# A change to a kernel

A Trainium2 kernel in raw Bass. Each change is traced through the code before it is run; then its result is given, and at the end why.

## The inputs

From the reference program:

~~~python
D_MODEL = 1024
BATCH = 1
SEQ = 1024
DEPTH = 1
HEAD_DIM = 64
NSA_HEADS = 4
NSA_KV_HEADS = 1
NSA_GROUP = NSA_HEADS // NSA_KV_HEADS
CMP_BLOCK = 32
CMP_STRIDE = 16
SEL_BLOCK = 32
SEL_TOPK = 4
WINDOW = 512
FORCE_SCORE = 1.0e4
S5_WIDTH = 256
S5_GROUP = 16
S5_GROUPS = S5_WIDTH // S5_GROUP
S5_STATE = 64
SB_HEADS = 4
D_FF = 2048
CONV_WIDTH = 3
Q_BLOCK = 128
NORM_EPS = 1e-6
NEG_INF = -1e30
N_BRANCHES = 3
NSA_Q = NSA_HEADS * HEAD_DIM
NSA_KV = NSA_KV_HEADS * HEAD_DIM
SB_WIDTH = SB_HEADS * HEAD_DIM
OFF_NSA_Q = 0
OFF_CMP = OFF_NSA_Q + NSA_Q
OFF_SEL = OFF_CMP + 2 * NSA_KV
OFF_WIN = OFF_SEL + 2 * NSA_KV
OFF_NSA_G = OFF_WIN + 2 * NSA_KV
OFF_S5 = OFF_NSA_G + NSA_HEADS * 3
OFF_SB = OFF_S5 + S5_WIDTH
OFF_MG = OFF_SB + 3 * SB_WIDTH
IN_COLS = OFF_MG + N_BRANCHES * D_MODEL
kernel_name = 'hybrid_nsa_s5_stickbreak_convffn'
~~~

The reference program's inputs, by name, type and shape:

~~~text
x: float32 [1, 1024, 1024]
norm_mix: float32 [1, 1024]
w_in: float32 [1, 1024, 4748]
nsa_q_gain: float32 [1, 64]
nsa_k_gain: float32 [1, 3, 64]
cmp_pe: float32 [1, 32, 64]
cmp_wk: float32 [1, 1, 32, 64, 64]
cmp_wv: float32 [1, 1, 32, 64, 64]
s5_a_re: float32 [1, 16, 64]
s5_a_im: float32 [1, 16, 64]
s5_log_dt: float32 [1, 16]
s5_b_re: float32 [1, 16, 64, 16]
s5_b_im: float32 [1, 16, 64, 16]
s5_c_re: float32 [1, 16, 16, 64]
s5_c_im: float32 [1, 16, 16, 64]
s5_d: float32 [1, 16, 16]
s5_w_glu: float32 [1, 256, 256]
w_br_nsa: float32 [1, 256, 1024]
w_br_s5: float32 [1, 256, 1024]
w_br_sb: float32 [1, 256, 1024]
w_out: float32 [1, 1024, 1024]
norm_ffn: float32 [1, 1024]
w_up: float32 [1, 1024, 4096]
conv_w: float32 [1, 3, 4096]
conv_b: float32 [1, 4096]
w_down: float32 [1, 2048, 1024]
~~~

## The kernel

This version passes the check below. Parts that the changes do not touch are left out, as marked.

~~~python
from contextlib import ExitStack
import concourse.bass as bass
from concourse import mybir
F32 = mybir.dt.float32
F32R = mybir.dt.float32r
BF16 = mybir.dt.bfloat16
I32 = mybir.dt.int32
ALU = mybir.AluOpType
ACT = mybir.ActivationFunctionType
AX = mybir.AxisListType
P = 128
D = 1024
L = 1024
KC = D // P
TB = L // P
HALF = 512
HD = 64
NH = 4
N_CMP = (L - 32) // 16 + 1
N_SEL = L // 32
TOPK = 4
FF = 2048
S5_CHUNK = 8
EPS = 1e-6
NEG = -1e30
FORCE = 1e4
SLOPES = [2.0 ** (-8.0 * (h + 1) / NH) for h in range(NH)]
SCALE = HD ** -0.5
GELU = ACT.Gelu_apprx_tanh
TWO_PI = 6.283185307179586
PI_A = 6.28125
PI_B = 0.0019350051879882812
PI_C = 3.0199159819567e-07
MAGIC = 12582912.0
OFF_Q, OFF_CMP, OFF_SEL, OFF_G, OFF_S5 = 0, 256, 384, 640, 652
OFF_SB, OFF_MG = 908, 1676
# ... lines 37 to 48 stand in the diff
PANELS += [("merge", (0, j)) for j in range(8)]
P_OUT = len(PANELS)
PANELS += [("out", (g, i)) for g in range(2) for i in range(4)]
# ... lines 52 to 60 stand in the diff
    ctx = ExitStack()
    with ctx:
        def sb(name, shape, dt=F32, at=ctx):
            return at.enter_context(nc.sbuf_tensor(name, shape, dt))
        def sem(name):
            return ctx.enter_context(nc.semaphore(name))
        ps = ctx.enter_context(nc.psum_tensor("ps", [P, 8, HALF], F32))
        hTh = sb("hTh", [P, KC, L], F32R)
        hTl = sb("hTl", [P, KC, L], F32R)
        raw = sb("raw", [P, 2, SLOT])
        wh = sb("wh", [P, 2, SLOT], F32R)
        wl = sb("wl", [P, 2, SLOT], F32R)
        zero1 = sb("zero1", [P, 1])
        ident = sb("ident", [P, P])
        ident16 = sb("ident16", [P, P], BF16)
        upper = sb("upper", [P, P])
        minus1 = sb("minus1", [P, P])
        strict = sb("strict", [P, P])
        diag_mask = sb("diag_mask", [P, P], BF16)
        edge_mask = sb("edge_mask", [P, P], BF16)
        diag_maskT = sb("diag_maskT", [P, P], BF16)
        edge_maskT = sb("edge_maskT", [P, P], BF16)
        cmp_mask = sb("cmp_mask", [P, TB, N_CMP], BF16)
        cmp_ok = sb("cmp_ok", [P, N_CMP])
        sel_m = sb("sel_m", [P, TB, N_SEL], BF16)
        sel_a = sb("sel_a", [P, TB, N_SEL], BF16)
        gain1 = sb("gain1", [P, KC])
        gain2 = sb("gain2", [P, KC])
        qgain = sb("qgain", [P, HD])
        kgain = sb("kgain", [P, 3, HD])
        peT = sb("peT", [P, 32])
        convw = sb("convw", [P, 3, 32])
        convb = sb("convb", [P, 32])
        rowss = sb("rowss", [P, 3, TB])
        gates = sb("gates", [P, TB, 12])
        small = sb("small", [P, 512])
        mix = ExitStack()
# ... lines 98 to 126 left out
        e_pow = [work0[:, 1024 * r:1024 * (r + 1)].rearrange("p (i m c) -> p i m c", i=8, m=8) for r in range(2)]
        x_st = [work0[:, 1024 * r:1024 * (r + 1)].rearrange("p (i j) -> p i j", i=8) for r in range(2)]
        c_pow = [work0[:, 2048 + 1024 * r:3072 + 1024 * r].rearrange("p (i m c) -> p i m c", i=8, m=8) for r in range(2)]
        mflat = mixT[:, :, :].rearrange("p a n -> p (a n)")
        mt = [mflat[:, 1024 * r:1024 * (r + 1)] for r in range(2)]
        dt4 = [mflat[:, 512 * r:512 * (r + 1)] for r in range(4)]
        def a3(o, n):
            return arena3[:, o:o + n]
        cT = [a3(0, 256), a3(256, 256)]
        cpack = [a3(512, 256), a3(768, 256)]
        b_bar = [a3(1024, 128), a3(1152, 128)]
        c_own = [a3(1280, 128), a3(1408, 128)]
        p_rev = [a3(1536 + 64 * i, 64).rearrange("p (i m) -> p i m", i=8) for i in range(2)]
        p_nat = [a3(1664 + 64 * i, 64).rearrange("p (i m) -> p i m", i=8) for i in range(2)]
        g_lag = a3(1792, 256)
        tab = [a3(2048 + 1024 * r, 1024).rearrange("p (i j) -> p i j", i=8) for r in range(2)]
        btmp = [a3(2048 + 128 * i, 128) for i in range(4)]
        craw = [a3(2560, 128), a3(2688, 128)]
        braw = [a3(2816, 128), a3(2944, 128)]
        def sm(i, n=8):
            return small[:, 8 * i:8 * i + n]
        def er(k, ri):
            return small[:, 352 + 80 * ri + 8 * k:360 + 80 * ri + 8 * k]
        a_pow = [[sm(27 + 2 * k), sm(28 + 2 * k)] for k in range(3)]
        mag8 = sm(33)
        row_even = small[:, 204:208]
        row_mask = small[:, 280:282]
        qS = arena1[:, 0:2048].rearrange("p (a n) -> p a n", a=2)
        kS = arena1[:, 2048:4096].rearrange("p (a n) -> p a n", a=2)
        vS = arena1[:, 4096:6144].rearrange("p (a n) -> p a n", a=8)
        work = [a3(512 * i, 512) for i in range(8)]
        zl, sp, lacc, wt = work[0:2], work[2:4], work[4:6], work[6:8]
        UNITS = [(h, q) for h2 in (0, 2) for q in range(2) for h in (h2, h2 + 1)]
        STEPS = []
        for g, (h, q) in enumerate(UNITS):
            for kb in range(4 * q + 3, -1, -1):
# ... lines 163 to 170 stand in the diff
        sq_tmp = arena1[:, 4096:6144]
        cmp_in = arena1[:, 0:32 * N_CMP].rearrange("p (l n) -> p l n", l=32)
        cmp_w = arena1[:, 2016:4064].rearrange("p (l e) -> p l e", l=32)
        q_tok = arena2[:, :].rearrange("p (t c) -> p t c", t=TB)
        kv_tok = a3(0, 2048).rearrange("p (t c) -> p t c", t=TB)
        kvcT = a3(2048, 1024)
        kcmpT, vcmp = a3(3072, 64), a3(3136, 64)
        NB = NH * N_CMP
        pcmp = arena2[:, 0:4 * NB].rearrange("p (n h c) -> p n h c", n=4, h=NH)
        pcT = [arena2[:, 1024:1536], arena2[:, 1536:2048]]
        wn = [arena2[:, 512 * i:512 * i + 512] for i in range(4)]
        php = a3(3200, 264).rearrange("p (n c) -> p n c", n=4)
        imp = a3(3464, 128).rearrange("p (n c) -> p n c", n=4)
        top8, tomark = a3(3592, 32), a3(3624, 32).rearrange("p (n c) -> p n c", n=4)
        mbias = a3(3656, 128).rearrange("p (n c) -> p n c", n=4)
        stat = [a3(3784 + 128 * i, 128).rearrange("p (h c) -> p h c", h=NH) for i in range(2)]
        score = small[:, 164:308].rearrange("p (n c) -> p n c", n=4)
        repl = small[:, 308:452].rearrange("p (n c) -> p n c", n=4)
        pmax = small[:, 452:468].rearrange("p (g h b) -> p g h b", g=2, h=NH)
        cmax, csum, rden, coef = small[:, 468:484], small[:, 484:500], small[:, 500:504], small[:, 504:508]
        gateT = merged[0:12, 6, :]
        kcn, kcsq = a3(3656, HD)[0:N_CMP], a3(3720, HD)[0:N_CMP]
        oacc = mixT[:, :, :].rearrange("p c l -> p (c l)").rearrange("p (n x) -> p n x", n=TB)
        th_s5, th_nsa = merged[:, 7, :], kvcT
        sems = {}
        def S(name):
            if name not in sems:
                sems[name] = sem(name)
            return sems[name]
        def n_prod(kind, arg):
            if kind == "col":
                return 2
            if kind == "row":
                return 1 if arg[1] == 0 else 4
            if kind == "gates":
                return 2
            if kind == "merge":
                return 4
            return 8 if arg[1] == 3 else 1
        def n_elem(kind):
            return {"col": 1024, "row": 1024, "gates": 96, "merge": 1280, "out": 1024}[kind]
        prod_after, n = [], 0
        for kind, arg in PANELS:
# ... lines 214 to 218 left out
        for p, (kind, arg) in enumerate(PANELS):
            per_slot[p % 2] += 32 if kind == "merge" else 16
# ... lines 221 to 278 left out
        def _(eng):
# ... lines 280 to 298 left out
            for p, (kind, arg) in enumerate(PANELS):
                if p >= 2:
                    eng.wait_ge(S("w_split"), p - 1)
# ... lines 302 to 305 left out
                                  w_in[0, :, arg:arg + P].rearrange("(k p) n -> p k n", p=P)).then_inc(landing, 16)
                elif kind == "row":
                    c0, i = arg
                    eng.dma_start(dst[:, 0:1024].rearrange("p (k n) -> p k n", k=4),
                                  w_in[0, i * 512:(i + 1) * 512, c0:c0 + 256].rearrange("(k p) n -> p k n", p=P)
                                  ).then_inc(landing, 16)
                elif kind == "gates":
                    eng.dma_start(dst[:, 0:96].rearrange("p (k n) -> p k n", k=KC),
                                  w_in[0, :, arg:arg + 12].rearrange("(k p) n -> p k n", p=P)).then_inc(landing, 16)
                elif kind == "merge":
                    b, j = arg
                    c0 = OFF_MG + b * D + j * P
                    eng.dma_start(dst[:, 0:1024].rearrange("p (k n) -> p k n", k=KC),
                                  w_in[0, :, c0:c0 + P].rearrange("(k p) n -> p k n", p=P)).then_inc(landing, 16)
                    eng.dma_start(dst[:, 1024:1280].rearrange("p (k n) -> p k n", k=2),
                                  w_mix[b][0, :, j * P:(j + 1) * P].rearrange("(k p) n -> p k n", p=P)
                                  ).then_inc(landing, 16)
                else:
                    g, i = arg
                    eng.dma_start(dst[:, 0:1024].rearrange("p (k n) -> p k n", k=2),
                                  w_out[0, i * 256:(i + 1) * 256, g * HALF:(g + 1) * HALF]
                                  .rearrange("(k p) n -> p k n", p=P)).then_inc(landing, 16)
                if p == 1:
                    load_x(range(4, TB))
                if p == 3:
                    load_constants()
                if p == 6:
                    eng.wait_ge(S("lag_read"), 1)
                    for m in range(S5_CHUNK):
                        eng.dma_start(lag_dram[:, :, S5_CHUNK - 1 - m, :],
                                      g_lag[16 * m:16 * m + 16, :].rearrange("p (g x) -> p g x", g=16)
                                      ).then_inc(S("lag_out"), 16)
                if p == 7:
                    eng.wait_ge(S("lag_out"), 16 * S5_CHUNK)
                    eng.wait_ge(S("toep_zero"), 1)
                    for r in range(S5_CHUNK):
# ... lines 342 to 348 stand in the diff
                    eng.wait_ge(S("pv_done"), NS)
                    eng.dma_start(cmp_w[0:HD], cmp_wk[0, 0].rearrange("l d e -> d l e")).then_inc(S("cmpw_in"), 16)
                    eng.dma_start(cmp_w[HD:P], cmp_wv[0, 0].rearrange("l d e -> d l e")).then_inc(S("cmpw_in"), 16)
                if p == P_OUT + 1:
                    eng.wait_ge(S("mT_lo"), KC)
                    for hf in range(2):
                        eng.dma_start(merged[:, 4 * hf:4 * hf + 4, :],
                                      x[0, hf * HALF:(hf + 1) * HALF, :].rearrange("(t p) d -> p t d", p=P)
                                      ).then_inc(S("x_again"), 16)
            def load_up(j, k):
                eng.dma_start(raw[:, k, 0:1024].rearrange("p (k n) -> p k n", k=KC),
                              w_up[0, :, bass.ds(j * P + k * FF, P)].rearrange("(k p) n -> p k n", p=P)
                              ).then_inc(S(f"up_in{k}"), 16)
            for k in range(2):
                eng.wait_ge(S("w_split"), NP - 1 + k)
                load_up(0, k)
            eng.wait_ge(S("x2_part"), 16)
            for hf in range(2):
                eng.dma_start(x2_dram[hf * HALF:(hf + 1) * HALF, :].rearrange("(t p) d -> p t d", p=P),
                              merged[:, 4 * hf:4 * hf + 4, :]).then_inc(S("x2_saved"), 16)
            with eng.Fori(1, 16) as j:
                for k in range(2):
                    eng.wait_ge(S("up_split"), 2 * j + (k - 1))
                    load_up(j, k)
            for d in range(16):
                g, i = d // 8, d % 8
                if d < 2:
                    eng.wait_ge(S("up_split"), 31 + d)
                else:
                    eng.wait_ge(S("dn_split"), d - 1)
                eng.dma_start(raw[:, d % 2, 0:1024].rearrange("p (k n) -> p k n", k=2),
                              w_down[0, i * 256:(i + 1) * 256, g * HALF:(g + 1) * HALF]
                              .rearrange("(k p) n -> p k n", p=P)).then_inc(S(f"dn_in{d % 2}"), 16)
                if d == 3:
                    eng.wait_ge(S("act_done"), 16)
                    eng.wait_ge(S("x2_saved"), 32)
# ... lines 385 to 395 left out
        def _(eng):
# ... lines 397 to 413 left out
                eng.wait_ge(s_in, v_in)
                eng.tensor_tensor(wh[:, p, 0:n], raw[:, p, 0:n], zero1[:, 0:1].broadcast_to((P, n)),
                                  ALU.add).then_inc(s_hi[0], 1)
                eng.wait_ge(*s_hi)
                eng.tensor_tensor(wl[:, p, 0:n], raw[:, p, 0:n], wh[:, p, 0:n].bitcast(F32),
                                  ALU.subtract).then_inc(s_lo, 1)
            def split_panel(p):
                if p >= 2:
                    eng.wait_ge(S("prod"), prod_after[p - 2] + (p == 2))
                split(p % 2, n_elem(PANELS[p][0]), S(f"w_in{p % 2}"), landed[p], (S("w_hi"), p + 1), S("w_split"))
            split_panel(0)
            split_panel(1)
            then(eng.memset(upper[:, :], -1.0))
            select(upper[:, :], [[-1, P]], ALU.is_ge, 0.0, 0, 1)
            then(eng.memset(strict[:, :], 1.0))
            select(strict[:, :], [[1, P]], ALU.is_gt, 0.0, 0, -1)
            then(eng.memset(minus1[:, :], -1.0))
            then(eng.memset(diag_mask[:, :], 0.0))
            select(diag_mask[:, :], [[-1, P]], ALU.is_ge, NEG, 0, 1)
            then(eng.memset(edge_mask[:, :], 0.0))
            select(edge_mask[:, :], [[1, P]], ALU.is_gt, NEG, 0, -1)
            then(eng.memset(diag_maskT[:, :], 0.0))
            select(diag_maskT[:, :], [[1, P]], ALU.is_ge, NEG, 0, -1)
            then(eng.memset(edge_maskT[:, :], 0.0))
            select(edge_maskT[:, :], [[-1, P]], ALU.is_gt, NEG, 0, 1)
            then(eng.memset(cmp_mask[:, :, :], 0.0))
            select(cmp_mask[:, :, :], [[P, TB], [-16, N_CMP]], ALU.is_ge, NEG, -31, 1)
            then(eng.memset(cmp_ok[:, :], 1.0))
            select(cmp_ok[:, :], [[-16, N_CMP]], ALU.is_ge, 0.0, -31, 1)
            then(eng.memset(sel_m[:, :, :], 1.0))
            select(sel_m[:, :, :], [[P, TB], [-32, N_SEL]], ALU.is_ge, 0.0, -32, 1)
            then(eng.memset(sel_m[:, :, 0:1], 0.0))
            then(eng.memset(sel_a[:, :, :], 0.0))
            select(sel_a[:, :, :], [[P, TB], [-32, N_SEL]], ALU.is_ge, FORCE, -32, 1)
            select(sel_a[:, :, :], [[P, TB], [-32, N_SEL]], ALU.is_ge, -1.0, 0, 1)
            eng.memset(sel_a[:, :, 0:1], FORCE).then_inc(S("consts"), 1)
# ... lines 450 to 459 stand in the diff
            select(kwinT[64:96, :], [[0, L]], ALU.not_equal, 1.0, -1, 1)
            then(eng.iota(kselT[64:65, :], pattern=[[1, L]], base=0, channel_multiplier=0,
                          allow_small_or_imprecise_dtypes=True))
            then(eng.iota(kwinT[64:65, :], pattern=[[1, L]], base=0, channel_multiplier=0,
                          allow_small_or_imprecise_dtypes=True))
            then(eng.memset(kselT[96:P, :], 1.0))
            select(kselT[96:P, :], [[1, L]], ALU.is_ge, 0.0, 0, -32)
            select(kselT[96:P, :], [[-1, L]], ALU.is_ge, 0.0, 31, 32)
            then(eng.memset(php, 0.0))
            for i in range(4):
                then(eng.memset(score[:, :, 32 + i:33 + i], -2.0 - i))
                then(eng.memset(tomark[:, :, 4 + i:5 + i], -2.0 - i))
            for i in range(2):
                then(eng.memset(stat[i], 0.0))
                for h in range(NH):
                    then(eng.memset(stat[i][:, h, 0:1], SLOPES[h]))
            eng.wait_ge(S("kT_ps"), 4)
            then(eng.memset(kv_tok[:, :, 128:129], 1.0))
            then(eng.memset(kv_tok[:, :, 191:192], 1.0))
            then(eng.iota(kcmpT[64:65, 0:N_CMP], pattern=[[16, N_CMP]], base=31, channel_multiplier=0,
                          allow_small_or_imprecise_dtypes=True))
            eng.wait_ge(S("cmp_done"), 2)
            then(eng.memset(qT[64:P, :, :, :], 0.0))
            for h in range(NH):
# ... lines 484 to 490 stand in the diff
                split(k, 1024, S(f"up_in{k}"), 16, (S("up_hi"), k + 1), S("up_split"))
            with eng.Fori(1, 16) as j:
                for k in range(2):
                    eng.wait_ge(S("up_done"), 2 * j + (k - 1))
                    split(k, 1024, S(f"up_in{k}"), 16 * j + 16, (S("up_hi"), 2 * j + (k + 1)), S("up_split"))
            for d in range(16):
                if d < 2:
                    eng.wait_ge(S("up_done"), 31 + d)
                else:
                    dn_consumed(eng, d - 2)
                split(d % 2, 1024, S(f"dn_in{d % 2}"), 16 * (d // 2 + 1), (S("dn_hi"), d + 1), S("dn_split"))
        @block.tensor
        def _(eng):
            mm = eng.matmul
            def mm3(out_, ah, al, bh, bl, first, last):
                mm(out_, ah, bh, start=first, stop=False, skip_group_check=True)
                mm(out_, ah, bl, start=False, stop=False, skip_group_check=True)
                return mm(out_, al, bh, start=False, stop=last, skip_group_check=True)
            def norm_transposes(tag, hf):
                eng.wait_ge(S("ident_ready"), 1)
                for c in range(KC):
                    g = hf * KC + c
                    if g >= 8:
                        eng.wait_ge(S(tag + "lo"), g - 3)
                    elif tag == "n2":
                        eng.wait_ge(S("x2_part"), TB + g + 1)
                    for k in range(4):
                        t = 4 * hf + k
                        eng.wait_ge(S(tag + "xn"), t + 1)
                        ins = eng.transpose(ps[:, n_bank(g), k * P:(k + 1) * P],
                                            xn[t % 6][:, c * P:(c + 1) * P], ident[:, :])
                    ins.then_inc(S(tag + "ps"), 1)
            def panel_ready(p):
                eng.wait_ge(S("w_split"), p + 1)
            def col_half(p, hf, bank, part=None):
                s = p % 2
# ... lines 527 to 552 left out
            def merge_piece(q, piece):
                p = merge_panel(q)
                s = p % 2
                b0 = 4 if q < 6 else 0
                if piece < 2:
                    panel_ready(p)
                    if q == 0:
                        eng.wait_ge(S("glu_sig"), 4)
                    else:
                        eng.wait_ge(S("th_done"), 2 * (q - 1) + piece + 1)
                    col_half(p, piece, b0 + piece)
                    return
                if q % 8 == 0:
                    eng.wait_ge(S("br_ready"), 2 * (q // 8 + 1))
                for hf in range(2):
                    if q == 0:
                        eng.wait_ge(S("glu_sig"), 4)
                    elif q == 16:
                        eng.wait_ge(S("br_read"), 32)
                        eng.wait_ge(S("on_read"), 2 * TB)
                    else:
                        eng.wait_ge(S("br_read"), 2 * (q - 1) + hf + 1)
                    for k in range(2):
                        w = slice(1024 + k * P, 1024 + (k + 1) * P)
                        t = slice(hf * HALF, (hf + 1) * HALF)
                        ins = mm3(ps[:, b0 + 2 + hf, :], wh[:, s, w], wl[:, s, w], br_h[:, k, t], br_l[:, k, t],
                                  k == 0, k == 1)
                    ins.then_inc(S("prod"), 1)
# ... lines 581 to 698 left out
                    eng.wait_ge(S("w_exp"), c - 2)
                mm(ps[:, c % 3, c0:HALF], kS[r, h // 2, kb * P:(kb + 1) * P],
                   qS[r, h // 2, q * HALF + c0:(q + 1) * HALF], start=True, stop=True).then_inc(S("z_ready"), 1)
            def sb_r(c):
                g, h, q, kb, c0, first, last = STEPS[c]
                eng.wait_ge(S("sp_ready"), c + 1)
                ins = mm(ps[:, c % 3, c0:HALF], upper[:, :], sp[c % 2][:, c0:HALF],
                         start=False, stop=True, skip_group_check=True)
                if not first:
                    eng.wait_ge(S("lacc_ready"), c - g)
                    k = (4 * q + 3 - kb) % 2
                    ins = mm(ps[:, c % 3, c0:HALF], minus1[:, :], lacc[k][:, c0:HALF],
                             start=False, stop=True, skip_group_check=True)
                ins.then_inc(S("r_ready"), 1)
            def sb_pv(c):
                g, h, q, kb, c0, first, last = STEPS[c]
                eng.wait_ge(S("w_ready"), c + 1)
                if first and g >= 2:
                    eng.wait_ge(S("o_read"), g - 1)
                mm(ps[64 * (h % 2):64 * (h % 2) + 64, 3, c0:HALF], vS[:, kb, h * HD:(h + 1) * HD],
                   wt[c % 2][:, c0:HALF], start=first, stop=last, skip_group_check=True).then_inc(S("pv_done"), 1)
            eng.wait_ge(S("consts"), 1)
            for c in range(0, NS + 4, 2):
                for i in (c, c + 1):
                    if i < NS:
                        sb_z(i)
                if 1 <= c <= NS:
                    sb_r(c - 1)
                for i in (c - 3, c - 2):
                    if 0 <= i < NS:
                        sb_pv(i)
                if c < NS:
                    sb_r(c)
                if c == S5_OUT:
                    s5_outputs()
                if c == S5_Y:
# ... lines 735 to 745 stand in the diff
                eng.wait_ge(S("w_exp"), NS)
                col_half(p, hf, hf)
            def q_bank(b):
                if b < 2:
                    eng.wait_ge(S("main_free"), 17 + b)
                else:
                    eng.wait_ge(S("o_read"), 8)
            row_panels(p + 1, q_bank)
            row_panels(p + 3, lambda b: eng.wait_ge(S("main_free"), 19 + b))
            panel_ready(p + 5)
            for hf in range(2):
                eng.wait_ge(S("main_free"), 23 + hf)
                for kc in range(KC):
                    w = slice(kc * 12, kc * 12 + 12)
                    t = slice(hf * HALF, (hf + 1) * HALF)
# ... lines 761 to 767 stand in the diff
            for tb in range(TB):
                ins = eng.transpose(ps[:, 0, tb * 12:tb * 12 + 12], gateT[:, tb * P:(tb + 1) * P], ident[0:12, 0:12])
            ins.then_inc(S("gate_ps"), 1)
            eng.wait_ge(S("k_normed"), 1)
            eng.wait_ge(S("br_read"), 12)
            for b in range(4):
                for k in range(4):
                    t, c0 = 4 * (b % 2) + k, 128 * (b // 2)
                    ins = eng.transpose(ps[0:HD, 4 + b, k * P:(k + 1) * P], kv_tok[:, t, c0:c0 + HD], ident[:, :])
                ins.then_inc(S("kT_ps"), 1)
            eng.wait_ge(S("cmpw_in"), 32)
            eng.wait_ge(S("cmp_in"), 1)
            for b in range(2):
                r = slice(64 * b, 64 * b + 64)
                if b == 0:
                    eng.wait_ge(S("gates_ready"), 1)
                else:
                    eng.wait_ge(S("main_free"), 24)
                for l in range(32):
                    ins = mm(ps[0:N_CMP, b, 0:HD], cmp_in[r, l, :], cmp_w[r, l, :], start=l == 0, stop=l == 31)
                ins.then_inc(S("cmp_done"), 1)
            eng.wait_ge(S("kcmp_normed"), 1)
            eng.wait_ge(S("main_free"), 25)
            eng.transpose(ps[0:HD, 2, 0:N_CMP], kcn, ident[0:N_CMP, 0:N_CMP]
                          ).then_inc(S("kcmpT_ps"), 1)
            def fill(k):
                q, r = 6 + k // 10, k % 10
                p = merge_panel(q)
                if r < 8:
                    hf = r // 4
                    if r == 0:
                        panel_ready(p)
                    if r % 4 == 0:
                        if q == 6:
                            eng.wait_ge(S("cmp_read"), 1 + hf)
                        else:
# ... lines 804 to 954 left out
            for q in range(16, 24):
                for piece in range(3):
                    merge_piece(q, piece)
# ... lines 958 to 1028 left out
        def _(eng):
# ... lines 1030 to 1110 left out
            def merge_gate(q, hf):
                p = merge_panel(q)
                th = th_s5 if q < 7 else th_nsa
                eng.wait_ge(S("prod"), prod_before(p) + hf + 1)
                if 1 <= q <= 8:
                    eng.wait_ge(S("br_read"), 2 * (q - 1) + hf + 1)
                elif q > 8:
                    eng.wait_ge(S("merge_done"), 2 * (q - 9) + hf + 1)
                eng.activation(th[:, hf * HALF:(hf + 1) * HALF], ps[:, hf + (4 if q < 6 else 0), :], ACT.Tanh, scale=0.5
                               ).then_inc(S("th_done"), 1)
            def sb_logs(cs):
                for f in range(3):
                    for c in cs:
                        c0 = STEPS[c][4]
                        a = zl[c % 2][:, c0:HALF]
                        if f == 0:
                            eng.wait_ge(S("z_ready"), c + 1)
                            if c >= 2:
                                eng.wait_ge(S("sp_ready"), c - 1)
                            eng.activation(a, ps[:, c % 3, c0:HALF], ACT.Abs).then_inc(S("abs_done"), 1)
                        elif f == 1:
                            eng.wait_ge(S("abs_done"), c + 1)
                            eng.activation(a, a, ACT.Exp, scale=-1.0).then_inc(S("zexp_done"), 1)
                        else:
                            eng.wait_ge(S("zexp_done"), c + 1)
                            eng.activation(a, a, ACT.Ln, bias=1.0).then_inc(S("l_ready"), 1)
            def sb_weight(c):
                c0 = STEPS[c][4]
                eng.wait_ge(S("r_ready"), c + 1)
                if c >= 2:
                    eng.wait_ge(S("pv_done"), c - 1)
                eng.activation(wt[c % 2][:, c0:HALF], ps[:, c % 3, c0:HALF], ACT.Exp).then_inc(S("w_exp"), 1)
            eng.wait_ge(S("x_ready"), 2)
            for c in range(0, NS + 2, 2):
                if c < NS:
                    sb_logs((c, c + 1))
                for i in (c - 1, c):
                    if 0 <= i < NS:
                        sb_weight(i)
                if c == S5_Y + 2:
                    for m in range(2):
                        eng.wait_ge(S("y_read"), 2 * m + 2)
                        eng.activation(mixT[:, m, :], mixT[:, m, :], GELU).then_inc(S("yg_ready"), 1)
                if c == S5_GLU:
# ... lines 1155 to 1170 stand in the diff
            eng.activation(small[0:N_CMP, 162:163], small[0:N_CMP, 161:162], ACT.Sqrt).then_inc(S("kc_rt"), 1)
            for op in PLAN:
                kind, n = op[0], op[1]
                if kind == "fill" and n % 10 in (3, 7):
                    merge_gate(6 + n // 10, n % 10 // 4)
                elif kind == "q" and n % 2:
                    eng.wait_ge(S("q_ps"), n + 1)
                    eng.wait_ge(S("cmp_done"), 2)
                    eng.activation(qT[0:HD, n, :, :].rearrange("p h q -> p (h q)"), ps[0:HD, 4 + n % 4, :], ACT.Copy
                                   ).then_inc(S("q_odd"), 1)
                elif kind == "half":
                    eng.wait_ge(S("pc_sub"), n + 1)
                    flat = arena2[:, 0:4 * NB]
                    eng.activation(flat, flat, ACT.Exp).then_inc(S("pc_exp"), 1)
                elif kind == "pc":
                    eng.wait_ge(S("pc_fill"), n + 1)
                    if n >= 2:
                        eng.wait_ge(S("pvc_done"), n - 1)
                    i = n + n // 4
                    eng.activation(pcT[n % 2][0:N_CMP, :], ps[0:N_CMP, 4 + i % 2, :], ACT.Copy
                                   ).then_inc(S("pcT_read"), 1)
                elif kind == "stat":
                    eng.wait_ge(S("t6_fill"), t6[op] + 1)
                    eng.activation(qT[64:96, n, :, :].rearrange("p h q -> p (h q)"), ps[64:96, 6, :], ACT.Copy
                                   ).then_inc(S("stat_read"), 1)
                elif kind == "st":
                    eng.wait_ge(S("st_fill"), n + 1)
                    if n >= 4:
                        eng.wait_ge(S("pv_nsa"), n - 3)
                    else:
                        eng.wait_ge(S("pvc_done"), TB)
                    eng.activation(wn[n % 4], ps[:, 4 + n % 2, :], ACT.Exp).then_inc(S("st_exp"), 1)
            for q in range(16, 24):
                for hf in range(2):
                    merge_gate(q, hf)
            eng.wait_ge(S("prod"), prod_after[P_OUT - 1])
# ... lines 1207 to 1243 left out
        def _(eng):
# ... lines 1245 to 1476 left out
            def merge(q, halves=(0, 1)):
                p = merge_panel(q)
                th = th_s5 if q < 7 else th_nsa
                for hf in halves:
                    t = slice(hf * HALF, (hf + 1) * HALF)
                    bank = 2 if 8 <= q < 16 else 6 + hf if q < 6 else 2 + hf
                    eng.wait_ge(S("th_done"), 2 * q + hf + 1)
                    eng.wait_ge(S("prod"), prod_before(p) + hf + 3)
                    dst = merged[:, q % 8, t] if q < 8 else th[:, t]
                    stt(dst, th[:, t], 1.0, ps[:, bank, :], ALU.add, ALU.mult).then_inc(S("br_read"), 1)
                    if q >= 8:
                        eng.wait_ge(S("br_read"), 2 * q + hf + 1)
                        tt(merged[:, q % 8, t], merged[:, q % 8, t], th[:, t], ALU.add
                           ).then_inc(S("merge_done"), 1)
# ... lines 1491 to 1515 left out
                if u == 0:
                    ins = eng.tensor_copy(nxt[:, c0:HALF], a[:, c0:HALF])
                else:
                    ins = tt(nxt[:, c0:HALF], lacc[u % 2][:, c0:HALF], a[:, c0:HALF], ALU.add)
                ins.then_inc(S("lacc_ready"), 1)
                eng.wait_ge(S("lacc_ready"), c + 1 - g)
            def sb_clip(c):
                g, h, q, kb, c0, first, last = STEPS[c]
                w = wt[c % 2]
                eng.wait_ge(S("w_exp"), c + 1)
                if kb >= 4 * q:
                    ins = stt(w[:, c0:c0 + P], w[:, c0:c0 + P], 1.0, strict[:, :], ALU.min, ALU.mult)
                    if c0 + P < HALF:
                        ins = ts(w[:, c0 + P:HALF], w[:, c0 + P:HALF], 1.0, None, ALU.min)
                else:
                    ins = ts(w[:, :], w[:, :], 1.0, None, ALU.min)
                ins.then_inc(S("w_ready"), 1)
            def sb_o(c):
                g, h, q = STEPS[c][:3]
                r = slice(64 * (h % 2), 64 * (h % 2) + 64)
                eng.wait_ge(S("pv_done"), c + 1)
                dst = qS if g < 2 else mixT
                eng.tensor_copy(dst[r, h // 2, q * HALF:(q + 1) * HALF], ps[r, 3, :]).then_inc(S("o_read"), 1)
            for c in range(0, NS + 4, 2):
                for i in (c, c + 1):
                    if i < NS:
                        sb_softplus(i)
                for i in (c, c + 1):
                    if i < NS:
                        sb_sum(i)
                    if 1 <= i <= NS:
                        sb_clip(i - 1)
                if c >= 3 and STEPS[c - 3][6]:
                    sb_o(c - 3)
                if c == S5_OUT + 2:
                    y_evac()
                if c == S5_Y + 2:
# ... lines 1553 to 1560 stand in the diff
                     [0 if m < 18 else 1 if m < 22 else 2])
                if m == 17:
                    eng.wait_ge(S("const_in"), 16 * 9)
                    eng.wait_ge(S("main_free"), 18)
                    for b in range(2):
                        ins = tt(cmp_in[:, 16 * b:16 * b + 16, :],
                                 kvcT.rearrange("p (n l) -> p l n", l=16)[:, :, b:b + N_CMP],
                                 over(peT[:, 16 * b:16 * b + 16].unsqueeze(2), (P, 16, N_CMP)), ALU.add)
                    ins.then_inc(S("cmp_in"), 1)
            qv = q_tok.rearrange("p t (h d) -> p (t h) d", h=NH)
            kvv = kv_tok.rearrange("p t (b d) -> p t b d", b=4)[:, :, 0:4:2, :]
            sqq = sq_tmp.rearrange("p (a d) -> p a d", d=HD)
            sqk = sq_tmp[:, 0:1024].rearrange("p (t b d) -> p t b d", t=TB, b=2)
            eng.wait_ge(S("main_free"), 26)
            then(tt(sqk, kvv, kvv, ALU.mult))
            then(eng.tensor_reduce(small[:, 32:48], sq_tmp[:, 0:1024].rearrange("p (a d) -> p a d", d=HD), AX.X, ALU.add))
            then(tt(sqq, qv, qv, ALU.mult))
            eng.tensor_reduce(small[:, 0:32], sqq, AX.X, ALU.add).then_inc(S("normed"), 1)
            eng.wait_ge(S("normed"), 1)
            ts(small[:, 0:48], small[:, 0:48], 1.0 / HD, EPS, ALU.mult, ALU.add).then_inc(S("qk_ms"), 1)
            eng.wait_ge(S("qk_rt"), 1)
            then(eng.reciprocal(small[:, 96:144], small[:, 48:96]))
            then(ts(small[:, 96:128], small[:, 96:128], SCALE, None, ALU.mult))
            rk = small[:, 128:144].rearrange("p (t b o) -> p t b o", t=TB, o=1)
            then(tt(kvv, kvv, over(rk, (P, TB, 2, HD)), ALU.mult))
# ... lines 1586 to 1592 stand in the diff
            for b in range(4):
                eng.wait_ge(S("kT_ps"), b + 1)
                dst = kselT if b < 2 else kwinT
                eng.tensor_copy(dst[0:HD, (b % 2) * HALF:(b % 2 + 1) * HALF], ps[0:HD, 4 + b, :]
                                ).then_inc(S("kT_read"), 1)
            eng.wait_ge(S("cmp_done"), 1)
            eng.tensor_copy(kcn, ps[0:N_CMP, 0, 0:HD]).then_inc(S("cmp_read"), 1)
            eng.wait_ge(S("cmp_read"), 1)
            then(tt(kcsq, kcn, kcn, ALU.mult))
            then(eng.tensor_reduce(small[0:N_CMP, 160:161], kcsq, AX.X, ALU.add))
            ts(small[0:N_CMP, 161:162], small[0:N_CMP, 160:161], 1.0 / HD, EPS, ALU.mult, ALU.add).then_inc(S("kc_ms"), 1)
            eng.wait_ge(S("cmp_done"), 2)
            eng.tensor_copy(vcmp[0:N_CMP, :], ps[0:N_CMP, 1, 0:HD]).then_inc(S("cmp_read"), 1)
            eng.wait_ge(S("kc_rt"), 1)
            then(eng.reciprocal(small[0:N_CMP, 163:164], small[0:N_CMP, 162:163]))
            stt(kcn, kcn, small[0:N_CMP, 163:164], kgain[0:N_CMP, 0, :], ALU.mult, ALU.mult).then_inc(S("kcmp_normed"), 1)
            eng.wait_ge(S("kcmpT_ps"), 1)
            eng.tensor_copy(kcmpT[0:HD, 0:N_CMP], ps[0:HD, 2, 0:N_CMP]).then_inc(S("kcmp_read"), 1)
            eng.wait_ge(S("gates_ready"), 1)
            def compressed(hb):
                eng.wait_ge(S("nsa_consts"), 1)
                if hb:
                    eng.wait_ge(S("pc_fill"), 4)
                for i in range(2):
                    m = 4 * hb + 2 * i
                    eng.wait_ge(S("cs_fill"), hb + 1)
                    for r in range(2):
                        ins = tt(pcmp[:, 2 * i + r], ps[:, 4 + 2 * hb + i, r * NB:(r + 1) * NB]
                                 .rearrange("p (h c) -> p h c", h=NH),
                                 over(cmp_mask[:, m + r, :].unsqueeze(1), (P, NH, N_CMP)), ALU.add)
                    ins.then_inc(S("cs_read"), 1)
                eng.wait_ge(S("cs_read"), 2 * hb + 2)
                pc3 = pcmp.rearrange("p n h c -> p (n h) c")
                then(eng.tensor_reduce(cmax, pc3, AX.X, ALU.max, negate=True))
                tt(pc3, pc3, over(cmax.unsqueeze(2), (P, 16, N_CMP)), ALU.add).then_inc(S("pc_sub"), 1)
                eng.wait_ge(S("pc_exp"), hb + 1)
                then(eng.tensor_reduce(csum, pc3, AX.X, ALU.add))
# ... lines 1630 to 1675 left out
            for op in PLAN:
                kind, n = op[0], op[1]
                if kind == "fill" and n % 10 >= 8:
                    merge(6 + n // 10, (n % 10 - 8,))
# ... lines 1680 to 1712 left out
            eng.wait_ge(S("prod"), prod_after[P_SBMERGE + 7])
# ... lines 1714 to 1718 left out
            for q in range(16, 24):
                merge(q)
# ... lines 1721 to 1793 left out
~~~

## The check

Each version is built for the chip and then run in the instruction-level simulator with its race detector on. The run must end, and the outputs must be finite and agree with the reference within bounds. A version can fail by a data race, a semaphore race, a deadlock, NaN or inf, wrong values, a read of memory that it has not written, or a refusal by the build. The simulator fills memory that was never written with NaN and refuses most reads of bytes that still belong to an earlier tile.

## Change 1, to the kernel above

~~~diff
--- before.py
+++ after.py
@@ -37,12 +37,11 @@
 PANELS = [("col", OFF_S5), ("col", OFF_S5 + P)]
 PANELS += [("col", OFF_SB + P * i) for i in range(4)]
 PANELS += [("row", (OFF_SB + 512, 0)), ("row", (OFF_SB + 512, 1))]
-P_S5MERGE = len(PANELS)
-PANELS += [("merge", (1, j)) for j in range(4)]
 P_NSAPROJ = len(PANELS)
 PANELS += [("col", OFF_CMP), ("row", (OFF_Q, 0)), ("row", (OFF_Q, 1)),
            ("row", (OFF_SEL, 0)), ("row", (OFF_SEL, 1)), ("gates", OFF_G)]
-PANELS += [("merge", (1, j)) for j in range(4, 8)]
+P_S5MERGE = len(PANELS)
+PANELS += [("merge", (1, j)) for j in range(8)]
 P_SBMERGE = len(PANELS)
 PANELS += [("merge", (2, j)) for j in range(8)]
 P_NSAMERGE = len(PANELS)
@@ -52,9 +51,7 @@
 NP = len(PANELS)
 SLOT = 1280
 def merge_panel(q):
-    if q < 8:
-        return P_S5MERGE + q if q < 4 else P_NSAPROJ + 6 + q - 4
-    return (P_SBMERGE if q < 16 else P_NSAMERGE) + q % 8
+    return (P_S5MERGE if q < 8 else P_SBMERGE if q < 16 else P_NSAMERGE) + q % 8
 def program(nc, x, norm_mix, w_in, nsa_q_gain, nsa_k_gain, cmp_pe, cmp_wk, cmp_wv,
             s5_a_re, s5_a_im, s5_log_dt, s5_b_re, s5_b_im, s5_c_re, s5_c_im, s5_d, s5_w_glu,
             w_br_nsa, w_br_s5, w_br_sb, w_out, norm_ffn, w_up, conv_w, conv_b, w_down, out, x2_dram):
@@ -163,8 +160,6 @@
                 STEPS.append((g, h, q, kb, max(0, kb - 4 * q) * P, kb == 4 * q + 3, kb == 0))
         NS = len(STEPS)
         S5_OUT, S5_Y, S5_GLU = 0, 6, 10
-        GATES_AT = {14 + 6 * q: q for q in range(4)}
-        BRANCH_AT = {16 + 6 * q: q for q in range(4)}
         qT = arena1[:, 0:4096].rearrange("p (n h q) -> p n h q", n=TB, h=NH)
         kselT = arena1[:, 4096:5120]
         kwinT = arena1[:, 5120:6144]
@@ -342,7 +337,7 @@
                         eng.dma_start(toep[16 * r:16 * r + 16, :, 16 * r:P],
                                       lag_dram[:, :, 0:S5_CHUNK - r, :].rearrange("c g k x -> c g (k x)")
                                       ).then_inc(S("toep_in"), 16)
-                if p == 9:
+                if p == 8:
                     eng.wait_ge(S("s5_y_ps"), 4)
                     load(wglu.rearrange("p (k n) -> p k n", k=2), s5_w_glu[0].rearrange("(k p) n -> p k n", p=P), "wglu_in")
                 if p == P_NSAPROJ:
@@ -450,10 +445,10 @@
             split_panel(2)
             eng.wait_ge(S("n1xn"), TB)
             eng.memset(s5w[:, 4096:6144], 0.0).then_inc(S("toep_zero"), 1)
-            for p in range(3, P_NSAPROJ + 10):
+            for p in range(3, P_NSAPROJ + 14):
                 split_panel(p)
             eng.wait_ge(S("normed"), 1)
-            eng.wait_ge(S("w_split"), P_NSAPROJ + 10)
+            eng.wait_ge(S("w_split"), P_NSAPROJ + 14)
             then(eng.memset(kselT[64:P, :], 0.0))
             then(eng.memset(kwinT[64:96, :], 0.0))
             select(kselT[64:96, :], [[0, L]], ALU.not_equal, 1.0, -2, 1)
@@ -484,7 +479,7 @@
                 then(eng.memset(qT[64:65, :, h, :], SLOPES[h]))
             eng.memset(zero1[:, :], 0.0).then_inc(S("nsa_consts"), 1)
             eng.wait_ge(S("nsa_consts"), 1)
-            for p in range(P_NSAPROJ + 10, NP):
+            for p in range(P_NSAPROJ + 14, NP):
                 split_panel(p)
             for k in range(2):
                 eng.wait_ge(S("prod"), prod_after[NP - 2 + k])
@@ -735,11 +730,6 @@
                     y_transposes()
                 if c == S5_GLU:
                     glu()
-                if c in GATES_AT:
-                    merge_piece(GATES_AT[c], 0)
-                    merge_piece(GATES_AT[c], 1)
-                if c in BRANCH_AT:
-                    merge_piece(BRANCH_AT[c], 2)
             p = P_NSAPROJ
             panel_ready(p)
             for hf in range(2):
@@ -761,7 +751,7 @@
                     ins = mm3(ps[0:12, hf, :], wh[:, (p + 5) % 2, w], wl[:, (p + 5) % 2, w],
                               hTh[:, kc, t], hTl[:, kc, t], kc == 0, kc == KC - 1)
                 ins.then_inc(S("prod"), 1)
-            for q in range(4, 6):
+            for q in range(6):
                 for piece in range(3):
                     merge_piece(q, piece)
             eng.wait_ge(S("gateT"), 2)
@@ -1155,16 +1145,13 @@
                     for k in range(4):
                         eng.wait_ge(S("glu_ps"), k + 1)
                         eng.activation(gl[k], ps[:, 4 + k, :], ACT.Sigmoid).then_inc(S("glu_sig"), 1)
-                if c in GATES_AT:
-                    merge_gate(GATES_AT[c], 0)
-                    merge_gate(GATES_AT[c], 1)
             eng.wait_ge(S("qk_ms"), 1)
             eng.activation(small[:, 48:96], small[:, 0:48], ACT.Sqrt).then_inc(S("qk_rt"), 1)
             eng.wait_ge(S("prod"), prod_after[P_NSAPROJ + 5])
             for hf in range(2):
                 eng.activation(gateT[:, hf * HALF:(hf + 1) * HALF], ps[0:12, hf, :], ACT.Sigmoid
                                ).then_inc(S("gateT"), 1)
-            for q in range(4, 6):
+            for q in range(6):
                 for hf in range(2):
                     merge_gate(q, hf)
             eng.wait_ge(S("kc_ms"), 1)
@@ -1553,8 +1540,6 @@
                     y_skip()
                 if c == S5_GLU + 2:
                     s5_glu()
-                if c in BRANCH_AT:
-                    merge(BRANCH_AT[c])
             for m in range(16, 26):
                 p = P_NSAPROJ
                 evac(m, [prod_before(p) + m - 15, prod_before(p + 2) + m - 17, prod_before(p + 4) + m - 21]
@@ -1586,7 +1571,7 @@
             tt(kvv, kvv, over(kgain[:, 1:3, :].unsqueeze(1), (P, TB, 2, HD)), ALU.mult).then_inc(S("k_normed"), 1)
             then(tt(qv, qv, over(small[:, 96:128].unsqueeze(2), (P, 32, HD)), ALU.mult))
             tt(qv, qv, over(qgain[:, :].unsqueeze(1), (P, 32, HD)), ALU.mult).then_inc(S("q_normed"), 1)
-            for q in range(4, 6):
+            for q in range(6):
                 merge(q)
             eng.wait_ge(S("gate_ps"), 1)
             eng.tensor_copy(gates[:, :, :].rearrange("p a b -> p (a b)"), ps[:, 0, 0:96]).then_inc(S("gates_ready"), 1)
~~~

### Trace

1. The hunks, in order.
- `PANELS`: the NSA projection panels move from 12..17 to 8..13. All eight S5 merge panels become 14..21. They were 8..11 and 18..21.
- `merge_panel`: q < 8 now maps to `P_S5MERGE + q`.
- `GATES_AT` and `BRANCH_AT` are deleted.
- Sync queue: the `wglu` load moves from p == 9 to p == 8. The `cmp_w` load at `P_NSAPROJ` is now also at p == 8.
- Pool: the two split bounds change from `P_NSAPROJ + 10` to `P_NSAPROJ + 14`.
- PE, ACT, DVE: merges 0..3 leave the stick-breaking loop, and the later loops become `range(6)`. They touch PSUM banks 4..7, `merged`, `th_s5`, `prod`, `th_done`, `br_read`.

2. Panel numbers. Before the NSA group there are 2 + 4 + 2 = 8 panels, so `P_NSAPROJ` = 8. Six panels follow, so `P_S5MERGE` = 14 and `P_SBMERGE` = 22. The old bound was 12 + 10 = 22 and the new one is 8 + 14 = 22, so Pool stops splitting at the same place. `P_OUT` stays 38. Panel order is NSA 8..13, then q = 0..7 at 14..21. PE consumes `p`, `p + 1`, `p + 3`, `p + 5`, then `merge_piece(0..5)`, then fills from q = 6, so the two orders agree.

3. Slots. Slot is p % 2. q = 0 sits at panel 14, slot 0; q = 3 at 17, slot 1; q = 5 at 19, slot 1, as it did before. `merge_piece` takes `s = p % 2` from `merge_panel(q)`, and the loader adds 32 per merge panel to the same `per_slot[p % 2]`. The NSA panels move by four, so their parity holds. Loader, splitter and consumer agree.

4. Can the loader hang at p == 8? It first issues panel 8 after `w_split` >= 7, then waits `s5_y_ps` >= 4, loads `wglu`, then waits `pv_done` >= NS. The `s5_y_ps` increments come from PE at c == `S5_OUT` = 0, and the work before that uses panels up to 7, already issued. The lag and toep loads at p == 6 and 7 are already issued too. `wglu` is loaded before the `pv_done` wait, so `glu()` at c == 10 is fed. With the merges gone from the loop, no step of the 48 needs panel 9. The textual order of the two `if` blocks decides this and it is the right way round.

5. Does the earlier `wglu` load lose an order? At p == 9 it also followed `w_split` >= 8. PE reaches c == 0 only after the V panels 6 and 7, and panel 7 needs `w_split` >= 8 through `panel_ready`. The retained wait on `s5_y_ps` therefore implies the lost one. The address of `wglu` is left out, but the ordering set is no weaker.

6. Does the earlier `cmp_w` load overwrite something live? `cmp_w` is arena1 columns 2016..4063, over `kS` and the tail of `qS`. Its wait is `pv_done` >= NS. PE issues every `sb_z` before the last `sb_pv`, and the Trainium skill's TensorE page says matmuls start and complete in program order, so every read of `qS` and `kS` is finished. `sb_o` writes `qS` only for g < 2, both with q = 0 and h of 0 or 1, thus columns 0..511. No overlap with 2016.

7. Splitter and `prod`. `split_panel(8)` waits `prod_after[6]`, a V panel consumed before the loop. `split_panel(14)` waits `prod_after[12]`, `split_panel(15)` waits `prod_after[13]`, the gates panel. `split_panel(21)` waits `prod_after[19]`, the end of q = 5. PE issues all of that without needing `nsa_consts`. Only after split 21 does Pool wait for `normed`. The remaining panels start at 22 after `nsa_consts`, as before.

8. Do the engines stall each other after the loop? PE does q = 0 pieces 0 and 1 into banks 4 and 5, then the branch into 6 and 7, with `glu_sig` >= 4 and `br_ready` >= 2. For q = 1 it needs `th_done` >= 1. ACT reaches gate 0 after `qk_ms` and `prod_after[P_NSAPROJ + 5]`. DVE signals `qk_ms` after `main_free` 26, which depends on the projections in panels 8..12, issued ahead of the merges. DVE then passes `q_normed` and enters `merge(0)`, needing `th_done` >= 1 and `prod_before(14) + 3`. The first comes from ACT's gate 0, and PE issues the work behind the second without waiting for DVE's merge. No cycle appears.

9. Counts in the merges. q = 1 gate hf = 0 waits `br_read` >= 1; q = 3 hf = 1 waits `br_read` >= 6; q = 5 hf = 1 waits 10. After q = 5, `br_read` is 12 and `th_done` 12. The `kT_ps` transposes wait `br_read` >= 12 before writing banks 4..7. Fill q = 6 starts from the same totals. Each gate wait is `prod_before(p) + hf + 1`, each branch wait `+ hf + 3`, matching the four increments of a merge panel.

10. Bank collisions? PE writes NSA columns to banks 0 and 1 after `w_exp` >= NS; later projection waits use `main_free`, and `o_read` >= 8 covers bank 3. Merges use 4..7, freed by `glu_sig` >= 4. Rewriting bank 4 for q = 1 waits on `th_done`, and 6 on `br_read`. The gates panel uses 0 and 1, and `gateT` >= 2 precedes the transposes into bank 0. Same bank, two engines: always a semaphore between.

11. `gateT` is `merged[0:12, 6, :]`, now written by ACT before merges 0..3 instead of after. Could a merge clobber it? `merge(q)` writes `merged[:, q % 8]` for q = 0..5, and the temporary `th_s5` is row 7. Row 6 is first written by merge 6 in `PLAN`, behind `gates_ready`, which follows `gate_ps`. The value survives.

12. Branch operands `br_h`, `br_l` must last until q = 5. They were already read by fills q = 6 and 7 afterwards, so their lifetime end is unchanged. Their addresses are left out. NSA evacuations write arena3 and arena2: `kvcT` lies over `lacc`, and the `prod` wait puts them behind the earlier PE reads. These evacuations already preceded merges 4..7.

13. Weighing. The diff removes overlap of merge work with the loop and keeps every handshake count. The riskiest new access is the pair of loads at p == 8; `s5_y_ps` >= 4 followed by `pv_done` >= NS closes it, the first before `glu()` and the second after all `kS` reads. The second riskiest is `gateT` written before merges 0..3, closed by the row indices. Nothing traced leads to a failure, so a pass is forecast, with the unprinted helpers as the remaining doubt.

Verdict before the run: it passes the check (chance of passing: 91 in 100).

### Result

The version passed the check. It also gave the right result on a Trainium2 chip.

## Why change 1 passed

A near version deadlocked:

~~~text
DeadlockException: Deadlock detected!
simulate(): machine quiescent with 11 timeline(s) still parked — deadlock:
  Core 0: SP waits for PE, PE waits for SP.
  The program has branches, so an instruction said to be still to come may never run.
  Core 0: SP is stuck at I-106 (DMACopy, kernel.py:345): pv_done (Sem117) is 9 and must be >= 48. PE I-1731 (Matmult, kernel.py:713) would add 1, but comes 13 instructions after I-1710, where PE is stuck; 38 more instructions would add to it.
[cut]
~~~

From that version to this one:

~~~diff
--- before.py
+++ after.py
@@ -338,5 +338,5 @@
                                       lag_dram[:, :, 0:S5_CHUNK - r, :].rearrange("c g k x -> c g (k x)")
                                       ).then_inc(S("toep_in"), 16)
-                if p == 9:
+                if p == 8:
                     eng.wait_ge(S("s5_y_ps"), 4)
                     load(wglu.rearrange("p (k n) -> p k n", k=2), s5_w_glu[0].rearrange("(k p) n -> p k n", p=P), "wglu_in")
~~~

The panel reorder moves `P_NSAPROJ` from 12 to 8. On the sync queue, panel 8 therefore also carries `eng.wait_ge(S("pv_done"), NS)`, where NS = 4·4 + 4·8 = 48. Anything the stick-breaking loop still needs from that queue must be issued before this wait. The `wglu` load is such a thing: `glu()` runs on PE at c == `S5_GLU` = 10. With `if p == 8:`, whose block stands above the `P_NSAPROJ` block, the load needs only `s5_y_ps` >= 4, whose increments stand in lines left out, and leaves before the queue parks on `pv_done`.

The near version kept `if p == 9:`. Its message shows SP stuck with `pv_done` at 9 of 48. By c == 10 PE has issued `sb_pv(0)` to `sb_pv(8)`, which is 9, and the one named matmul plus 38 more make up the missing 39. PE thus sits in `glu()`, likely on `wglu_in` (its body is left out), while the load stands behind the wait only PE can satisfy. The rule comes from the code and the message: a queue runs its waits in order, so a load behind a wait cannot feed work that must precede that wait. Before the change, `P_NSAPROJ` = 12 put p == 9 ahead of the wait. This version also ran correctly on the chip.

The trace in hindsight. Step 4 decided it: it saw both blocks meet at p == 8 and that "The textual order of the two `if` blocks decides this". The near version did not swap the blocks, but its deadlock bears out that a `wglu` load behind the `pv_done` wait hangs. Steps 5, 7, 8, 10 and 12 rest partly on left-out lines: the V panels before the loop, the source of `br_ready`, `row_panels`, and the addresses of `wglu` and `br_h`. Step 4 also takes for granted that `glu()` waits for the `wglu` load and that the `s5_y_ps` increments come at c == 0; neither is printed. The pass shows that the handshake counts and the branch operands, whose last reads are still fills q = 6 and 7, caused no detected failure in the simulated run, and the chip gave the right result.

To carry over. When a reorder moves a panel index that carries a long wait on an in-order DMA queue, list every load placed at a fixed index after it and check that no work needed to satisfy the wait depends on that load.
